# A change to a kernel

A Trainium2 kernel in Tile. Each change is traced through the code before it is run; then its result is given, and at the end why.

## The inputs

From the reference program:

~~~python
D_MODEL = 1024
BATCH = 1
SEQ = 256
DEPTH = 2
GRID_W = 64
CTX_LEN = 256
HEAD_DIM = 64
BRANCH_WIDTH = 512
N_BRANCH = 3
SGU_GROUPS = 4
SGU_GROUP_DIM = BRANCH_WIDTH // SGU_GROUPS
SGU_CHUNK = 128
SWA_Q_HEADS = BRANCH_WIDTH // HEAD_DIM
SWA_KV_HEADS = 2
SWA_GROUP = SWA_Q_HEADS // SWA_KV_HEADS
SWA_WINDOW = 128
SWA_BLOCK = 128
ROPE_BASE = 10000.0
GLA_HEADS = 4
GLA_DK = 64
GLA_DV = BRANCH_WIDTH // GLA_HEADS
GLA_RANK = 16
GLA_NORMALIZER = 16.0
GLA_CHUNK = 64
FFN_DIM = 4 * D_MODEL
EPS = 1e-6
IN_SPLITS = (
    BRANCH_WIDTH, BRANCH_WIDTH,
    SWA_Q_HEADS * HEAD_DIM, SWA_KV_HEADS * HEAD_DIM, SWA_KV_HEADS * HEAD_DIM,
    GLA_HEADS * GLA_DK, GLA_HEADS * GLA_DK, BRANCH_WIDTH, BRANCH_WIDTH,
    GLA_RANK, GLA_RANK,
    N_BRANCH * D_MODEL,
)
IN_DIM = sum(IN_SPLITS)
kernel_name = 'hybrid_gated_dit_block'
_first_inputs = setup_inputs
_narrow_inputs = setup_inputs
~~~

The reference program's inputs, by name, type and shape:

~~~text
x: float32 [1, 256, 1024]
c: float32 [1, 1024]
ctx: float32 [1, 256, 1024]
c_ctx: float32 [1024]
w_ada: float32 [2, 1024, 6144]
b_ada: float32 [2, 6144]
w_in: float32 [2, 1024, 6432]
q_norm: float32 [2, 64]
k_norm: float32 [2, 64]
sink: float32 [2, 8]
sgu_norm: float32 [2, 512]
w_sgu: float32 [2, 4, 128, 128]
b_sgu: float32 [2, 4, 128]
w_gate_f: float32 [2, 16, 256]
b_gate_f: float32 [2, 256]
w_gate_b: float32 [2, 16, 256]
b_gate_b: float32 [2, 256]
gla_norm: float32 [2, 128]
w_br: float32 [2, 3, 512, 1024]
w_o: float32 [2, 1024, 1024]
w_ff1: float32 [2, 1024, 4096]
w_ff2: float32 [2, 4096, 1024]
~~~

## The kernel

This version passes the check below. Parts that the changes do not touch are left out, as marked.

~~~python
import numpy as np
import concourse.bacc as bacc
import concourse.bass as bass
import concourse.tile as tile
from concourse import mybir
from concourse.bass_utils import run_bass_kernel_spmd
from concourse.masks import make_identity
F32 = mybir.dt.float32
F32R = mybir.dt.float32r
BF16 = mybir.dt.bfloat16
U8 = mybir.dt.uint8
AF = mybir.ActivationFunctionType
ALU = mybir.AluOpType
AX = mybir.AxisListType
P = 128
D = 1024
KT = D // P
SEQ = 256
DEPTH = 2
HD = 64
NH = 8
NKV = 2
BW = 512
FF = 4096
GRID_W = 64
EPS = 1e-6
CONST_GELU = float(np.sqrt(2.0 / np.pi))
# ... lines 28 to 70 stand in the diff
    parts = []
    for l in range(DEPTH):
        win = w["w_in"][l]
        mats = {"w_in": win, "w_ada": w["w_ada"][l], "w_o": w["w_o"][l],
                "w_ff1": w["w_ff1"][l], "w_ff2": w["w_ff2"][l],
                "w_kvz": np.concatenate([win[:, C_KB:C_KB + 256], win[:, C_Z:C_Z + 32]], 1)}
        for s in layer_chunks(l):
            if s[0] == "B":
                _, m, c0, n, kk = s
                a = mats[m][kk * P:(kk + 2) * P, c0:c0 + n].reshape(2, P, n).transpose(1, 0, 2)
            elif s[0] == "A":
                _, m, r0, c0 = s
                a = mats[m][r0:r0 + D, c0:c0 + P].reshape(KT, P, P).transpose(1, 0, 2)
            else:
                _, b, n2 = s
# ... lines 86 to 88 left out
def ada_tasks(l):
    if l == 0:
        return [(0, n, (0, 1)) for n in range(16, 48)]
    return [(1, n, (0, 1) if n < 16 else (0,)) for n in range(48)]
def shape_constants():
# ... lines 94 to 112 left out
    same = (m // 64) == (ll // 64)
    mi = m % 64
    li = ll % 64
    tri = np.zeros((6, P, P), np.float32)
    tri[TRI_D1F] = same * ((mi <= li) * 1.0 - (mi <= 32) * 1.0)
    tri[TRI_D1B] = same * ((mi >= li) * 1.0 - (mi >= 31) * 1.0)
    tri[TRI_LF] = same * (mi <= li)
    tri[TRI_LB] = same * (mi >= li)
    tri[TRI_D2F] = same * (mi > li)
    tri[TRI_D2B] = same * (mi < li)
    tri /= 16.0
    ind = ((i // 64) == np.arange(2)[None, :]) / 16.0
# ... lines 125 to 137 stand in the diff
    def pools(self, st):
        tc = self.tc
        sb = lambda name, bufs: st.enter_context(tc.tile_pool(name=name, bufs=bufs))
        ps = lambda name, bufs: st.enter_context(
            tc.tile_pool(name=name, bufs=bufs, space=bass.MemoryType.PSUM))
        self.cp = sb("const", 1)
# ... lines 144 to 149 stand in the diff
        self.psc = ps("psc", 2)
    def big(self, shape, dt=F32, name="big"):
# ... lines 152 to 157 stand in the diff
        return self.pmm.tile([P, 512], F32, tag="mm", name="mm")
    def sm_bank(self):
        return self.psm.tile([P, 512], F32, tag="sm", name="sm")
    def sc_bank(self):
        return self.psc.tile([P, 512], F32, tag="sc", name="sc")
# ... lines 163 to 168 left out
        self.bg = []
        self.bg_rate = 0.0
        self.bg_acc = 0.0
    def emit_chunk(self):
# ... lines 173 to 175 left out
        raw = self.wp.tile([P, 1024], F32, tag="raw", bufs=4, name="raw")
        src = self.a["wpk"][self.offs[i]:self.offs[i + 1]].rearrange("(p n) -> p n", p=P)
        nc.sync.dma_start(raw[:, :n], src)
        hi = self.wp.tile([P, 1024], F32R, tag="whi", name="whi")
        lo = self.wp.tile([P, 1024], F32R, tag="wlo", name="wlo")
# ... lines 181 to 184 left out
    def chunk(self, spec):
        i = self.used
        assert self.specs[i] == spec, (self.specs[i], spec)
        self.used += 1
        while self.emitted < min(i + 1 + SPLIT_AHEAD, len(self.specs)):
            self.emit_chunk()
        self.bg_acc += self.bg_rate
        while self.bg_acc >= 1.0 and self.bg:
            self.bg.pop(0)()
            self.bg_acc -= 1.0
        return self.split.pop(i)
    def mm(self, out, lhsT, rhs, start, stop, **kw):
        self.nc.tensor.matmul(out, lhsT, rhs, start=start, stop=stop, **kw)
    def split_hl(self, hi, lo, src):
        self.nc.scalar.copy(hi, src)
# ... lines 200 to 218 stand in the diff
        nc, cp, a = self.nc, self.cp, self.a
        self.ident = cp.tile([P, P], F32, name="ident")
        make_identity(nc, self.ident)
        self.identb = cp.tile([P, P], BF16, name="identb")
        nc.vector.tensor_copy(self.identb, self.ident)
        self.ones = cp.tile([P, P], F32, name="ones")
# ... lines 225 to 244 stand in the diff
    def layer_params(self, l):
        nc, cp, a = self.nc, self.cp, self.a
        pb = cp.tile([P, 648], F32, tag="parb", name="parb")
        nc.sync.dma_start(pb, a["par_b"][l].partition_broadcast(P))
        pf = cp.tile([P, 5], F32, tag="parf", name="parf")
        nc.sync.dma_start(pf, a["par_f"][l])
        self.qg, self.kg = pb[:, 0:64], pb[:, 64:128]
        self.sink, self.bsgu = pb[:, 128:136], pb[:, 136:648]
        self.sgain = pf[:, 0:4]
        self.nsink = cp.tile([P, 8], F32, tag="nsink", name="nsink")
        nc.vector.tensor_scalar(self.nsink, self.sink, -1.0, None, op0=ALU.mult)
# ... lines 256 to 278 stand in the diff
        nc.vector.tensor_scalar(thv, thv, 0.5, None, op0=ALU.mult)
        self.csil = cp.tile([P, KT, 4], F32R, name="csil")
        self.split_hl(self.csil[:, :, 0:2], self.csil[:, :, 2:4], thv)
        self.sil = cp.tile([P, 2, D], F32, name="sil")
        nc.scalar.dma_start(self.sil, a["cond"].partition_broadcast(P))
    def cond_rows(self):
        nc = self.nc
        for c in range(2):
            th = self.wp.tile([P, D], F32, tag="raw", bufs=4, name="silt")
            nc.scalar.activation(th, self.sil[:, c], AF.Tanh, scale=0.5)
            nc.vector.scalar_tensor_tensor(th, th, 1.0, self.sil[:, c], op0=ALU.add, op1=ALU.mult)
# ... lines 290 to 301 stand in the diff
                        self.mm(ps[:4, :], self.csil[:, k, :], w[:, kk * 512:(kk + 1) * 512],
# ... lines 303 to 317 stand in the diff
        else:
            nc.vector.tensor_tensor(o, r, b, op=ALU.add)
            if part == 2:
                nc.vector.tensor_scalar(o, o, 0.5, None, op0=ALU.mult)
    def ada_task(self, l, n, conds):
        nc = self.nc
# ... lines 324 to 360 stand in the diff
    def proj_b(self, mat, c0, n, h, tts, sub=None):
        ps = {t: self.mm_bank() for t in tts}
        for kc in range(4):
            hi, lo = self.chunk(("B", mat, c0, n, 2 * kc))
            for t in tts:
                f = 0 if sub is None or t not in sub else sub[t]
                for kk in range(2):
                    k = 2 * kc + kk
                    hh = h[0][k // 4][:, k % 4, t * P:(t + 1) * P]
                    hl = h[1][k // 4][:, k % 4, t * P:(t + 1) * P]
                    wh = hi[:, kk * n + f:(kk + 1) * n]
                    wl = lo[:, kk * n + f:(kk + 1) * n]
                    o = ps[t][:, f:n]
                    self.mm(o, hh, wh, k == 0, False)
# ... lines 375 to 389 stand in the diff
        lat = tt < 2
        kvz = self.tr(name="kvz")
        nc.scalar.copy(kvz[:, :288], ps[:, :288])
        k3 = kvz[:, 0:128].rearrange("p (h d) -> p h d", h=2)
        sq = self.tr(name="ksq")
        nc.scalar.activation(sq[:, :128], kvz[:, 0:128], AF.Square)
        ss = self.small(2, "kss")
# ... lines 397 to 404 stand in the diff
            nc.scalar.copy(KS[:, :, 0, u, :].bitcast(F32R), kn)
        for u in range(2):
            nc.vector.tensor_tensor(KS[:, :, 1, u, :], kn, KS[:, :, 0, u, :], op=ALU.subtract)
        pt = self.sm_bank()
        for v in range(2):
            for x in range(2):
                c = (v * 2 + x) * P
                nc.tensor.transpose(pt[:, c:c + P], KS[:, v, x].rearrange("p u d -> p (u d)"), self.ident)
        nc.scalar.copy(KTt[:, :, tt * P:(tt + 1) * P], pt.rearrange("p (a t) -> p a t", a=4))
        v3 = kvz[:, 128:256].rearrange("p (h d) -> p h d", h=2)
        self.split_hl(V[:, tt, :, 0:HD], V[:, tt, :, HD:2 * HD], v3)
        if zT is not None:
# ... lines 417 to 465 stand in the diff
        nk = 512 - k0
        kcs = list(range(k0 // P, 4))
        for hp in range(4):
            kv = hp // 2
            Pt = self.tp.tile([P, 2, 512], F32, tag="t4k", bufs=4, name="Pt")
            mx = self.small(2, "mx")
            Ss = []
            for u in range(2):
# ... lines 474 to 476 left out
                self.mm(o, QT[:, h], KTt[:, kv * 2, k0:512], True, False)
                self.mm(o, QT[:, h], KTt[:, kv * 2 + 1, k0:512], False, not lat)
                if lat:
                    mc = 1 if tt == 0 else 0
# ... lines 481 to 486 stand in the diff
            lsum = self.small(2, "lsum")
# ... lines 488 to 501 stand in the diff
                    self.mm(pt[:, kc * P:(kc + 1) * P], Pt[:, u, kc * P:(kc + 1) * P], dg, True, True)
                src = pt[:, k0:512].rearrange("p (c t) -> p c t", t=P)
                hi = PT[:, 0, kcs[0]:4, u]
                lo = PT[:, 1, kcs[0]:4, u]
# ... lines 506 to 518 left out
    def sgu(self, l, h, tts):
        nc = self.nc
        nt = len(tts) * P
        vn = self.big([P, 4, 4, P], name="vn")
# ... lines 523 to 529 stand in the diff
            r = self.rstd(ss, 4, 1.0 / P, 4 * EPS, "v")
            nc.vector.tensor_tensor(vn[:, t], g.rearrange("p (g d) -> p g d", g=4),
# ... lines 532 to 543 stand in the diff
                self.bsgu[:, j * P:(j + 1) * P].unsqueeze(1).to_broadcast([P, len(tts), P]),
                op0=ALU.mult, op1=ALU.add)
# ... lines 546 to 553 stand in the diff
        self.mm(pl, zT[:, tt * P:(tt + 1) * P], self.wg, True, True)
        ab = self.tr(name="gab")
        nc.scalar.activation(ab, pl, AF.Abs)
        nc.scalar.activation(ab, ab, AF.Exp, scale=-1.0)
        nc.scalar.activation(ab, ab, AF.Ln, bias=1.0)
        nc.vector.scalar_tensor_tensor(ab, pl, 0.0, ab, op0=ALU.min, op1=ALU.subtract)
        gh = self.tp.tile([P, 512], F32R, tag="t2k", name="gh")
        gl = self.tp.tile([P, 512], F32R, tag="t2k", name="gl_")
        self.split_hl(gh, gl, ab)
        def cums(which):
            ps = self.sc_bank()
            pv = ps.rearrange("p (h r d) -> p h r d", h=4, r=2)
            for r in range(2):
                tr = self.tri[:, which + r]
# ... lines 568 to 584 left out
        if full:
# ... lines 586 to 594 left out
            for i in range(3):
                pt = self.sm_bank()
# ... lines 597 to 638 left out
    def gla_stream(self, l, s, qk, v, zT, full, fin):
        nc = self.nc
        F, B = slice(0, 64), slice(64, 128)
# ... lines 642 to 645 left out
            Ast, qinT = [self.tp.tile([P, 2, 512], F32, tag="t4k", bufs=4, name=f"gla{i}") for i in "AQ"]
# ... lines 647 to 658 left out
        for i in range(4):
            cf, cb = i, 3 - i
            f, _ = E(cf)
            _, b = E(cb)
# ... lines 663 to 670 left out
        for ci in range(2):
            tt = s * 2 + ci
            o = self.sc_bank()
            for hh in range(4):
                cs = slice(hh * P, (hh + 1) * P)
# ... lines 676 to 680 left out
            sq = self.tr(name="osq")
            nc.scalar.activation(sq, o, AF.Square)
            ss = self.small(4, "oss")
            nc.vector.tensor_reduce(ss, sq.rearrange("p (h d) -> p h d", h=4), axis=AX.X, op=ALU.add)
            r = self.rstd(ss, 4, 1.0 / P, 64 * EPS, "o")
            nc.vector.tensor_tensor(Ast[:, ci].rearrange("p (h d) -> p h d", h=4),
                                    o.rearrange("p (h d) -> p h d", h=4),
                                    r.unsqueeze(2).to_broadcast([P, 4, P]), op=ALU.mult)
        return Ast
    def gla_out(self, l, h, on, tts):
        nc = self.nc
# ... lines 692 to 699 stand in the diff
        for t in tts:
# ... lines 701 to 707 stand in the diff
                                           s2[:, :, ts], op0=ALU.mult, op1=ALU.mult)
            self.split_hl(C[0][:, :, ts], C[1][:, :, ts], cv)
        return C
# ... lines 711 to 722 stand in the diff
                nc.vector.scalar_tensor_tensor(mg, th[:, :nt], 1.0, pp[:, :nt], op0=ALU.add, op1=ALU.mult)
            else:
                nc.vector.scalar_tensor_tensor(th[:, :nt], th[:, :nt], 1.0, pp[:, :nt],
                                               op0=ALU.add, op1=ALU.mult)
# ... lines 727 to 764 stand in the diff
            f = 256 if last and t >= 2 else 0
            nc.scalar.copy(qk[:, t, f:], ps[t][:, f:])
        v = self.big([P, 4, 512], name="v")
# ... lines 768 to 815 stand in the diff
            t = self.big([P, KT, SEQ], name="x")
            self.nc.sync.dma_start(t, self.a["xT"][s])
            x.append(t)
        return x
    def build(self, st):
        self.pools(st)
        self.start_stream()
# ... lines 823 to 836 stand in the diff
    xs = np.stack([w["x"][0], w["ctx"][0]], 0)
    cond = np.stack([w["c"][0], w["c_ctx"]], 0)
    wg = np.zeros((DEPTH, 33, 4, 2, HD), np.float32)
    for r, nm in enumerate("fb"):
# ... lines 841 to 875 left out
~~~

## The check

Each version is built for the chip and then run in the instruction-level simulator with its race detector on. The run must end, and the outputs must be finite and agree with the reference within bounds. A version can fail by a data race, a semaphore race, a deadlock, NaN or inf, wrong values, a read of memory that it has not written, or a refusal by the build. The simulator fills memory that was never written with NaN and refuses most reads of bytes that still belong to an earlier tile. Tile gives a tile its slot at its first write; tiles of one tag take their slots in the order in which the code first writes them, while other ready work may be reordered; a deadlock over slots is found when the kernel is built. The race detector takes semaphore waits and drains, with what follows from them, as order. Queue order serves between TensorE's matmuls and transposes, except in the row-tile case below; on another engine it does not order a compute instruction's write after an earlier compute instruction's read, whatever the distance. It also counts as data races, when nothing orders them, two engines on one PSUM bank and 32-partition quadrant, reads included; two matmuls from different row tiles of one tiling mode into one bank and quadrant; and two Pool instructions in which different Q7 cores both read or both write the same 16 partitions, the cores being counted from each operand's start partition. A wait on an engine's compute instruction covers its earlier compute instructions. Most reads of SBUF or PSUM bytes last written under another tensor's name are refused, padding included.

## Change 1, to the kernel above

~~~diff
--- before.py
+++ after.py
@@ -28,43 +28,53 @@
 C_U, C_VA, C_QB, C_KB, C_QC, C_KC, C_VC, C_RC, C_Z, C_G = (
     0, 512, 1024, 1536, 1792, 2048, 2304, 2816, 3328, 3360)
 SPLIT_AHEAD = 2
+BG_RATE = 0.8
 TRI_D1F, TRI_D1B, TRI_LF, TRI_LB, TRI_D2F, TRI_D2B = range(6)
 def layer_chunks(l):
     out = []
     def bgroup(mat, c0, n):
         for kk in range(0, KT, 2):
             out.append(("B", mat, c0, n, kk))
+    def agroup(mat, r0, ns):
+        for n in ns:
+            out.append(("A", mat, r0, n * P))
+    last = l == DEPTH - 1
     if l == 0:
-        for c0 in range(0, 2 * D, 512):
+        for c0 in ADA_START:
             bgroup("w_ada", c0, 512)
-    bgroup("w_kvz", 0, 288)
-    bgroup("w_in", C_QB, 512)
+    for mat, c0, n in QKV_ORDER[l]:
+        bgroup(mat, c0, n)
+    bgroup("w_in", C_QC, 512)
+    bgroup("w_in", C_VC, 512)
     bgroup("w_in", C_VA, 512)
-    for j in range(4):
-        out.append(("A", "w_in", 0, C_U + j * P))
+    agroup("w_in", 0, range(C_U // P, C_U // P + 4))
     def branch(b):
         for n in range(KT):
             out.append(("A", "w_in", 0, C_G + b * D + n * P))
             if n % 2 == 0:
                 out.append(("R", b, n // 2))
     branch(0)
-    bgroup("w_in", C_QC, 512)
-    bgroup("w_in", C_VC, 512)
     branch(1)
-    for j in range(4):
-        out.append(("A", "w_in", 0, C_RC + j * P))
+    agroup("w_in", 0, range(C_RC // P, C_RC // P + 4))
     branch(2)
-    for n in range(KT):
-        out.append(("A", "w_o", 0, n * P))
-    for g in ffn_order():
-        for j in range(8):
-            if g[0] == 1:
-                out.append(("A", "w_ff1", 0, (g[1] * 8 + j) * P))
+    for _ in range(1 if last else 2):
+        agroup("w_o", 0, range(KT))
+    for kind, g in FFN_ORDER:
+        if kind == 1:
+            if g == 0 and not last:
+                agroup("w_ff1", 0, range(LAT_FIRST))
+                agroup("w_ff1", 0, range(LAT_FIRST))
+                agroup("w_ff1", 0, range(LAT_FIRST, 8))
             else:
-                out.append(("A", "w_ff2", g[1] * D, j * P))
+                agroup("w_ff1", 0, range(g * 8, g * 8 + 8))
+        else:
+            for _ in range(2 if g == 3 and not last else 1):
+                agroup("w_ff2", g * D, range(KT))
     return out
-def ffn_order():
-    return [(1, 0), (1, 1), (2, 0), (1, 2), (2, 1), (1, 3), (2, 2), (2, 3)]
+FFN_ORDER = [(1, 0), (1, 1), (2, 0), (1, 2), (2, 1), (1, 3), (2, 2), (2, 3)]
+LAT_FIRST = 3
+ADA_START = (0, 1024, 512, 1536)
+QKV_ORDER = [[("w_kvz", 0, 288), ("w_in", C_QB, 512)], [("w_in", C_QB, 512), ("w_kvz", 0, 288)]]
 def chunk_cols(spec):
     return 2 * spec[3] if spec[0] == "B" else 1024
 def pack_weights(w):
@@ -125,13 +135,13 @@
     sel = np.stack([same & (mi <= li), same & (mi >= li)], 0)
     big = np.concatenate([
         m0, m1,
-        tri.transpose(1, 0, 2).reshape(P, -1),
         ind,
         sel.transpose(1, 0, 2).reshape(P, -1),
     ], 1).astype(np.float32)
     comb = np.array([[1, 0], [0, 1], [1, 0], [0, 1]], np.float32)
     return {"rope": np.ascontiguousarray(rope.astype(np.float32)),
-            "consts": np.ascontiguousarray(big), "comb": comb}
+            "consts": np.ascontiguousarray(big), "comb": comb,
+            "tri": np.ascontiguousarray(tri.transpose(1, 0, 2).reshape(P, -1))}
 class Builder:
     def __init__(self, tc, a):
         self.tc, self.nc, self.a = tc, tc.nc, a
@@ -144,6 +154,7 @@
         self.wp = sb("weights", 3)
         self.gp = sb("big", 13)
         self.tp = sb("trans", 6)
+        self.bp = sb("back", 4)
         self.sp = sb("small", 2)
         self.pmm = ps("pmm", 4)
         self.psm = ps("psm", 2)
@@ -152,6 +163,8 @@
         return self.gp.tile(shape, dt, tag="g8", name=name)
     def tr(self, n=512, name="t"):
         return self.tp.tile([P, n], F32, tag="t2k", name=name)
+    def trb(self, n=512, name="tb"):
+        return self.bp.tile([P, n], F32, tag="b2k", name=name)
     def small(self, n, name):
         return self.sp.tile([P, n], F32, tag="sm_" + name, name=name)
     def mm_bank(self):
@@ -200,19 +213,18 @@
         self.nc.vector.tensor_tensor(lo, src, hi.bitcast(F32), op=ALU.subtract)
     def rstd(self, ss, n, scale, eps, name):
         nc = self.nc
-        v = self.small(n, "v" + name)
-        nc.vector.tensor_scalar(v, ss, scale, eps, op0=ALU.mult, op1=ALU.add)
         r = self.small(n, "r" + name)
-        nc.gpsimd.tensor_tensor(r, v, self.mhalf[:, :n], op=ALU.pow)
+        nc.vector.tensor_scalar(r, ss, scale, eps, op0=ALU.mult, op1=ALU.add)
+        nc.gpsimd.tensor_tensor(r, r, self.mhalf[:, :n], op=ALU.pow)
         return r
     def gelu2(self, ps, n):
         nc = self.nc
-        x2 = self.tr(name="gx2")
+        x2 = self.trb(name="gx2")
         nc.scalar.activation(x2[:, :n], ps, AF.Square)
         nc.gpsimd.tensor_scalar(x2[:, :n], x2[:, :n], 0.044715, 1.0, op0=ALU.mult, op1=ALU.add)
         nc.vector.tensor_tensor(x2[:, :n], ps, x2[:, :n], op=ALU.mult)
         nc.scalar.activation(x2[:, :n], x2[:, :n], AF.Tanh, scale=CONST_GELU)
-        g = self.tr(name="gl")
+        g = self.trb(name="gl")
         nc.vector.scalar_tensor_tensor(g[:, :n], x2[:, :n], 1.0, ps, op0=ALU.add, op1=ALU.mult)
         return g
     def load_constants(self):
@@ -225,20 +237,17 @@
         nc.vector.memset(self.ones, 1.0)
         self.mhalf = cp.tile([P, 8], F32, name="mhalf")
         nc.vector.memset(self.mhalf, -0.5)
-        cst = self.big([P, 1282], name="cst")
+        cst = self.big([P, 514], name="cst")
         nc.scalar.dma_start(cst, a["consts"])
         self.maskb = cp.tile([P, 2, P], BF16, name="maskb")
         nc.vector.tensor_copy(self.maskb.rearrange("p a b -> p (a b)"), cst[:, 0:256])
-        self.tri = cp.tile([P, 6, P], F32R, name="tri")
-        nc.vector.tensor_copy(self.tri.rearrange("p a b -> p (a b)"), cst[:, 256:1024])
         self.ind = cp.tile([P, 2], F32R, name="ind")
-        nc.vector.tensor_copy(self.ind, cst[:, 1024:1026])
+        nc.vector.tensor_copy(self.ind, cst[:, 256:258])
         self.selm = cp.tile([P, 2, P], U8, name="selm")
-        nc.vector.tensor_copy(self.selm.rearrange("p a b -> p (a b)"), cst[:, 1026:1282])
+        nc.vector.tensor_copy(self.selm.rearrange("p a b -> p (a b)"), cst[:, 258:514])
         self.comb = cp.tile([4, 2], F32, name="comb")
         nc.scalar.dma_start(self.comb, a["comb"])
         self.zrow = []
-        self.ada_raw = [cp.tile([P, 2, 48], F32, name=f"ada_raw{l}") for l in range(DEPTH)]
         self.ada = [cp.tile([P, 2, 48], F32, name=f"ada{l}") for l in range(DEPTH)]
         self.bada = cp.tile([P, DEPTH, 48], F32, name="bada")
         nc.scalar.dma_start(self.bada, a["b_adaf"])
@@ -256,23 +265,22 @@
         self.ggain = cp.tile([P, 1], F32, tag="ggain", name="ggain")
         nc.vector.tensor_scalar(self.ggain, pf[:, 4:5], 0.5, None, op0=ALU.mult)
         self.ropeg = {}
+        ropeg = cp.tile([P, 2, 2, 2, HD], F32, tag="ph_w", name="ropeg")
         rope = self.tp.tile([P, 2, 2, HD], F32, tag="t2k", name="rope")
         nc.sync.dma_start(rope, a["rope"])
         for nm, g in (("q", self.qg), ("k", self.kg)):
-            t = cp.tile([P, 2, 2, HD], F32, tag="ropeg" + nm, name="ropeg" + nm)
+            t = ropeg[:, len(self.ropeg)]
             nc.vector.tensor_tensor(t.rearrange("p a b d -> p (a b) d"),
                                     rope.rearrange("p a b d -> p (a b) d"),
                                     g.unsqueeze(1).to_broadcast([P, 4, HD]), op=ALU.mult)
             self.ropeg[nm] = t
-        self.wg = cp.tile([33, 512], F32, tag="wg", name="wg")
-        nc.sync.dma_start(self.wg, a["wg"][l])
-        self.wsT = cp.tile([P, 4, P], F32, tag="wsT", name="wsT")
+        self.wsT = cp.tile([P, 4, P], F32, tag="ph_s", name="wsT")
         nc.sync.dma_start(self.wsT, a["wsT"][l])
     def cond_setup(self):
         nc, cp, a = self.nc, self.cp, self.a
-        cT = cp.tile([P, KT, 2], F32, name="cT")
+        cT = self.tr(name="cT")[:, :16].rearrange("p (k c) -> p k c", c=2)
         nc.sync.dma_start(cT, a["condT"])
-        th = self.small(16, "cth")
+        th = self.tr(name="cth")[:, :16]
         thv = th.rearrange("p (k c) -> p k c", c=2)
         nc.scalar.activation(thv, cT, AF.Tanh, scale=0.5)
         nc.vector.scalar_tensor_tensor(thv, thv, 1.0, cT, op0=ALU.add, op1=ALU.mult)
@@ -290,12 +298,10 @@
             nc.vector.tensor_scalar(self.sil[:, c], th, 0.5, None, op0=ALU.mult)
     def ada_start(self):
         nc = self.nc
-        out = self.sm_bank()
-        ov = out[:, :32].rearrange("p (n c) -> p n c", c=2)
-        for g in range(4):
+        for g, c0 in enumerate(ADA_START):
             ps = self.sc_bank()
             for kc in range(4):
-                hi, lo = self.chunk(("B", "w_ada", g * 512, 512, 2 * kc))
+                hi, lo = self.chunk(("B", "w_ada", c0, 512, 2 * kc))
                 for kk in range(2):
                     k = 2 * kc + kk
                     for q, w in enumerate((hi, lo)):
@@ -303,15 +309,23 @@
                                 start=(k == 0 and q == 0), stop=(k == KT - 1 and q == 1))
             rows = self.tp.tile([4, 512], F32, tag="t2k", name="adarow")
             nc.scalar.copy(rows, ps[:4, :])
+            if g % 2 == 0:
+                out = self.sm_bank()
+                ov = out[:, :16].rearrange("p (q n c) -> p q n c", q=2, c=2)
             for j in range(4):
-                self.mm(ov[:, g * 4 + j, :], rows[:, j * P:(j + 1) * P], self.comb, True, True)
-        nc.vector.tensor_copy(self.ada_raw[0][:, :, 0:16], ov.rearrange("p n c -> p c n"))
-        self.ada_finish(0, 0, 2)
-        self.ada_finish(0, 1, 2)
+                self.mm(ov[:, g % 2, j, :], rows[:, j * P:(j + 1) * P], self.comb, True, True)
+            if g % 2 == 1:
+                n0 = (g // 2) * 4
+                for q in range(2):
+                    o = self.ada[0][:, :, q * 8 + n0:q * 8 + n0 + 4]
+                    b = self.bada[:, 0, q * 8 + n0:q * 8 + n0 + 4].unsqueeze(1).to_broadcast([P, 2, 4])
+                    nc.vector.tensor_tensor(o, ov[:, q].rearrange("p n c -> p c n"), b, op=ALU.add)
+                    if q == 1:
+                        nc.vector.tensor_scalar(o, o, 1.0, None, op0=ALU.add)
     def ada_finish(self, l, part, nc_):
         nc = self.nc
         s = slice(part * 8, part * 8 + 8)
-        o, r = self.ada[l][:, :nc_, s], self.ada_raw[l][:, :nc_, s]
+        o = r = self.ada[l][:, :nc_, s]
         b = self.bada[:, l, s].unsqueeze(1).to_broadcast([P, nc_, 8])
         if part in (1, 4):
             nc.vector.scalar_tensor_tensor(o, r, 1.0, b, op0=ALU.add, op1=ALU.add)
@@ -324,37 +338,41 @@
         raw = self.wp.tile([P, D], F32, tag="raw", bufs=4, name="adaw")
         nc.sync.dma_start(raw, self.a["w_adaT"][l, n])
         for c in conds:
-            junk = self.tp.tile([P, D], BF16, tag="t2k", name="junk")
+            junk = self.bp.tile([P, D], BF16, tag="b2k", name="junk")
             nc.vector.scalar_tensor_tensor(junk, raw, 1.0, self.sil[:, c], op0=ALU.mult, op1=ALU.mult,
-                                           accum_out=self.ada_raw[l][:, c, n:n + 1])
+                                           accum_out=self.ada[l][:, c, n:n + 1])
         if n % 8 == 7:
             self.ada_finish(l, n // 8, len(conds))
-    def modulate(self, l, s, x, part, h):
+    def norm_start(self):
+        return self.sm_bank()
+    def norm_add(self, st, xk, k):
+        sq = self.bp.tile([P, SEQ], F32, tag="b1k", bufs=2, name="sq")
+        self.nc.scalar.activation(sq, xk, AF.Square)
+        for t in range(2):
+            self.mm(st[:, t:t + 1], sq[:, t * P:(t + 1) * P], self.ones[:, 0:1], k == 0 and t == 0,
+                    k == KT - 1, skip_group_check=True)
+    def norm_rows(self, st):
+        nc = self.nc
+        r = self.rstd(st[:, :2], 2, 1.0 / D, EPS, "n")
+        R = self.sm_bank()
+        for t in range(2):
+            dg = self.tp.tile([P, P], F32, tag="dg", bufs=2, name="dg")
+            nc.vector.tensor_scalar(dg, self.ident, r[:, t:t + 1], None, op0=ALU.mult)
+            self.mm(R[:, t * P:(t + 1) * P], self.ones, dg, True, True)
+        return R
+    def modulate(self, l, s, x, part, h, R, ks=range(KT)):
         nc = self.nc
         c0 = s * SEQ
         sc = self.ada[l][:, s, part * 8 + 8:part * 8 + 16]
         sh = self.ada[l][:, s, part * 8:part * 8 + 8]
-        sq = self.big([P, KT, SEQ], name="sq")
-        nc.scalar.activation(sq, x, AF.Square)
-        ssum = self.tr(name="ssum")
-        nc.vector.tensor_reduce(ssum[:, :SEQ], sq.rearrange("p k t -> p t k"), axis=AX.X, op=ALU.add)
-        st = self.sm_bank()
-        for t in range(2):
-            self.mm(st[:, t:t + 1], ssum[:, t * P:(t + 1) * P], self.ones[:, 0:1], True, True)
-        r = self.rstd(st[:, :2], 2, 1.0 / D, EPS, "n")
-        R = self.sm_bank()
-        for t in range(2):
-            dg = self.tp.tile([P, P], F32, tag="dg", bufs=4, name="dg")
-            nc.vector.tensor_scalar(dg, self.ident, r[:, t:t + 1], None, op0=ALU.mult)
-            self.mm(R[:, t * P:(t + 1) * P], self.ones, dg, True, True)
-        for k in range(KT):
-            t = self.tr(name="nt")
-            nc.vector.scalar_tensor_tensor(t[:, :SEQ], x[:, k, :], sc[:, k:k + 1], R[:, :SEQ],
+        for k in ks:
+            t = self.bp.tile([P, SEQ], F32, tag="b1k", bufs=2, name="nt")
+            nc.vector.scalar_tensor_tensor(t, x[:, k, :], sc[:, k:k + 1], R[:, :SEQ],
                                            op0=ALU.mult, op1=ALU.mult)
             hi = h[0][k // 4][:, k % 4, c0:c0 + SEQ]
             lo = h[1][k // 4][:, k % 4, c0:c0 + SEQ]
-            nc.scalar.activation(hi, t[:, :SEQ], AF.Identity, bias=sh[:, k:k + 1])
-            nc.vector.scalar_tensor_tensor(lo, t[:, :SEQ], sh[:, k:k + 1], hi.bitcast(F32),
+            nc.scalar.activation(hi, t, AF.Identity, bias=sh[:, k:k + 1])
+            nc.vector.scalar_tensor_tensor(lo, t, sh[:, k:k + 1], hi.bitcast(F32),
                                            op0=ALU.add, op1=ALU.subtract)
     def new_h(self, name):
         return [[self.big([P, 4, 512], F32R, name=f"{name}{p}{i}") for i in range(2)] for p in range(2)]
@@ -375,15 +393,18 @@
                     self.mm(o, hh, wl, False, False)
                     self.mm(o, hl, wh, False, k == KT - 1)
         return ps
-    def proj_a(self, spec, act, nt, nk=KT, off=0, w=None):
+    def proj_a(self, spec, act, c0, c1, nk=KT, off=0, w=None, ps=None):
         hi, lo = w if w is not None else self.chunk(spec)
-        ps = self.mm_bank()
+        if ps is None:
+            ps = self.mm_bank()
+        o = ps[:, c0:c1]
         for k in range(nk):
             xh, xl = act(k)
+            xh, xl = xh[:, c0:c1], xl[:, c0:c1]
             c = off + k * P
-            self.mm(ps[:, :nt], hi[:, c:c + P], xh, k == 0, False)
-            self.mm(ps[:, :nt], hi[:, c:c + P], xl, False, False)
-            self.mm(ps[:, :nt], lo[:, c:c + P], xh, False, k == nk - 1)
+            self.mm(o, hi[:, c:c + P], xh, k == 0, False)
+            self.mm(o, hi[:, c:c + P], xl, False, False)
+            self.mm(o, lo[:, c:c + P], xh, False, k == nk - 1)
         return ps
     def kv_prep(self, l, ps, tt, KTt, V, zT):
         nc = self.nc
@@ -397,8 +418,10 @@
         nc.vector.tensor_reduce(ss, sq[:, :128].rearrange("p (h d) -> p h d", h=2), axis=AX.X, op=ALU.add)
         r = self.rstd(ss, 2, 1.0 / HD, EPS, "k")
         nc.vector.tensor_tensor(k3, k3, r.unsqueeze(2).to_broadcast([P, 2, HD]), op=ALU.mult)
-        kn = self.head_rope(kvz[:, 0:128], sq[:, :256], 2, tt, "k") if lat else k3
-        if not lat:
+        kn = k3
+        if lat:
+            self.head_rope(kvz[:, 0:128], sq[:, :128], sq[:, 128:256], 2, tt, "k")
+        else:
             nc.vector.tensor_tensor(k3, k3, self.kg.unsqueeze(1).to_broadcast([P, 2, HD]), op=ALU.mult)
         KS = self.tr(name="KS").rearrange("p (v l u d) -> p v l u d", v=2, l=2, u=2)
         for u in range(2):
@@ -417,49 +440,41 @@
             pz = self.sm_bank()
             nc.tensor.transpose(pz[:32, :P], kvz[:, 256:288], self.ident)
             nc.vector.tensor_copy(zT[:32, tt * P:(tt + 1) * P], pz[:32, :P])
-    def head_rope(self, xn, tmp, nh, tt, nm):
-        nc = self.nc
-        n = nh * HD
-        x3 = xn.rearrange("p (h d) -> p h d", h=nh)
-        t1 = tmp[:, 0:n].rearrange("p (h d) -> p h d", h=nh)
-        t2 = tmp[:, n:2 * n].rearrange("p (h d) -> p h d", h=nh)
+    def head_rope(self, xn, t1, t2, nh, tt, nm):
+        nc = self.nc
         g = self.ropeg[nm]
-        nc.gpsimd.tensor_tensor(t1, x3, g[:, 0, tt].unsqueeze(1).to_broadcast([P, nh, HD]), op=ALU.mult)
-        nc.vector.tensor_tensor(t2, x3, g[:, 1, tt].unsqueeze(1).to_broadcast([P, nh, HD]), op=ALU.mult)
-        o = xn.rearrange("p (h s b d) -> p (h s) b d", h=nh, s=2, b=2)
-        a = tmp[:, 0:n].rearrange("p (h s b d) -> p (h s) b d", h=nh, s=2, b=2)
-        b = tmp[:, n:2 * n].rearrange("p (h s b d) -> p (h s) b d", h=nh, s=2, b=2)
+        hd = lambda t: t.rearrange("p (h d) -> p h d", h=nh)
+        rot = lambda t: t.rearrange("p (h s b d) -> p (h s) b d", h=nh, s=2, b=2)
+        nc.gpsimd.tensor_tensor(hd(t1), hd(xn), g[:, 0, tt].unsqueeze(1).to_broadcast([P, nh, HD]), op=ALU.mult)
+        nc.vector.tensor_tensor(hd(t2), hd(xn), g[:, 1, tt].unsqueeze(1).to_broadcast([P, nh, HD]), op=ALU.mult)
         for q in range(2):
-            nc.vector.tensor_tensor(o[:, :, q], a[:, :, q], b[:, :, 1 - q], op=ALU.add)
-        return x3
-    def q_prep(self, l, ps, tt, scr):
+            nc.vector.tensor_tensor(rot(xn)[:, :, q], rot(t1)[:, :, q], rot(t2)[:, :, 1 - q], op=ALU.add)
+    def q_prep(self, l, q, tt):
         nc = self.nc
         lat = tt < 2
-        q = self.tr(name="q")
-        nc.scalar.copy(q, ps)
-        tmp = self.tp.tile([P, 1024], F32, tag="t4k", bufs=4, name="qtmp")
-        nc.scalar.activation(tmp[:, :512], q, AF.Square)
+        t1, t2 = self.tr(name="qt1"), self.tr(name="qt2")
+        nc.scalar.activation(t1, q, AF.Square)
         ss = self.small(8, "qss")
-        nc.vector.tensor_reduce(ss, tmp[:, :512].rearrange("p (h d) -> p h d", h=8), axis=AX.X, op=ALU.add)
+        nc.vector.tensor_reduce(ss, t1.rearrange("p (h d) -> p h d", h=8), axis=AX.X, op=ALU.add)
         r = self.rstd(ss, 8, 1.0 / HD, EPS, "q")
         q3 = q.rearrange("p (h d) -> p h d", h=8)
         nc.vector.tensor_tensor(q3, q3, r.unsqueeze(2).to_broadcast([P, 8, HD]), op=ALU.mult)
         if lat:
-            self.head_rope(q, tmp, 8, tt, "q")
+            self.head_rope(q, t1, t2, 8, tt, "q")
         else:
             nc.vector.tensor_tensor(q3, q3, self.qg.unsqueeze(1).to_broadcast([P, 8, HD]), op=ALU.mult)
-        QS = self.tp.tile([P, 8, 2, HD], F32, tag="t4k", bufs=4, name="QS")
-        nc.scalar.copy(QS[:, :, 0].bitcast(F32R), q3)
-        nc.vector.tensor_tensor(QS[:, :, 1], q3, QS[:, :, 0], op=ALU.subtract)
         QT = self.tp.tile([P, 8, P], F32R, tag="t4k", bufs=4, name="QT")
-        for hf in range(2):
+        for hf, t in ((0, t1), (1, t2)):
+            hs = slice(hf * 4, hf * 4 + 4)
+            QS = t.rearrange("p (h l d) -> p h l d", h=4, l=2)
+            nc.scalar.copy(QS[:, :, 0].bitcast(F32R), q3[:, hs])
+            nc.vector.tensor_tensor(QS[:, :, 1], q3[:, hs], QS[:, :, 0], op=ALU.subtract)
             pt = self.sm_bank()
             for j in range(4):
-                nc.tensor.transpose(pt[:, j * P:(j + 1) * P],
-                                    QS[:, hf * 4 + j].rearrange("p l d -> p (l d)"), self.ident)
-            nc.scalar.copy(QT[:, hf * 4:hf * 4 + 4].rearrange("p h t -> p (h t)"), pt)
+                nc.tensor.transpose(pt[:, j * P:(j + 1) * P], QS[:, j].rearrange("p l d -> p (l d)"), self.ident)
+            nc.scalar.copy(QT[:, hs].rearrange("p h t -> p (h t)"), pt)
         return QT
-    def attention(self, l, tt, QT, KTt, V, BT):
+    def attention(self, l, tt, QT, KTt, V, BT, ahead=None):
         nc = self.nc
         lat = tt < 2
         k0 = 0 if lat else 256
@@ -481,6 +496,8 @@
                     self.mm(S[:, mc * P:(mc + 1) * P], self.identb, self.maskb[:, tt], False, True)
                 nc.vector.reduce_max(mx[:, u:u + 1], o, axis=AX.X)
                 Ss.append(o)
+            if hp == 1 and ahead is not None:
+                ahead()
             nm = self.small(2, "nm")
             nc.vector.scalar_tensor_tensor(nm, mx, -0.125, self.nsink[:, hp * 2:hp * 2 + 2],
                                            op0=ALU.mult, op1=ALU.min)
@@ -488,14 +505,14 @@
             for u in range(2):
                 nc.scalar.activation(Pt[:, u, k0:512], Ss[u], AF.Exp, bias=nm[:, u:u + 1], scale=0.125,
                                      accum_out=lsum[:, u:u + 1])
-            es = self.small(2, "es")
+            es = mx
             nc.vector.tensor_tensor(es, nm, self.sink[:, hp * 2:hp * 2 + 2], op=ALU.add)
             nc.scalar.activation(es, es, AF.Exp)
             nc.vector.tensor_tensor(lsum, lsum, es, op=ALU.add)
             nc.vector.reciprocal(lsum, lsum)
             PT = self.big([P, 2, 4, 2, P], F32R, name="PT")
             for u in range(2):
-                dg = self.tp.tile([P, P], F32, tag="dg", bufs=4, name="dgp")
+                dg = self.tp.tile([P, P], F32, tag="dg", bufs=2, name="dgp")
                 nc.vector.tensor_scalar(dg, self.ident, lsum[:, u:u + 1], None, op0=ALU.mult)
                 pt = self.sm_bank()
                 for kc in kcs:
@@ -523,7 +540,7 @@
         ps = self.proj_b("w_in", C_VA, 512, h, tts)
         for t in tts:
             g = self.gelu2(ps[t], 512)
-            sq = self.tr(name="vsq")
+            sq = self.trb(name="vsq")
             nc.scalar.activation(sq, g, AF.Square)
             ss = self.small(4, "vss")
             nc.vector.tensor_reduce(ss, sq.rearrange("p (g d) -> p g d", g=4), axis=AX.X, op=ALU.add)
@@ -532,12 +549,12 @@
                                     r.unsqueeze(2).to_broadcast([P, 4, P]), op=ALU.mult)
         A = [self.big([P, 4, 512], F32R, name=f"A{i}") for i in range(2)]
         for j in range(4):
-            pu = self.proj_a(("A", "w_in", 0, C_U + j * P), self.act_of(h, nt), nt)
+            pu = self.proj_a(("A", "w_in", 0, C_U + j * P), self.act_of(h), 0, nt)
             gu = self.gelu2(pu[:, :nt], nt)
             s = self.sm_bank()
             for t in tts:
                 self.mm(s[:, t * P:(t + 1) * P], vn[:, t, j], self.wsT[:, j], True, True)
-            w = self.tr(name="sw")
+            w = self.trb(name="sw")
             nc.vector.scalar_tensor_tensor(
                 w[:, :nt].rearrange("p (t q) -> p t q", q=P), s[:, :nt].rearrange("p (t q) -> p t q", q=P),
                 self.sgain[:, j:j + 1],
@@ -546,8 +563,8 @@
             nc.vector.scalar_tensor_tensor(w[:, :nt], w[:, :nt], 0.5, gu[:, :nt], op0=ALU.mult, op1=ALU.mult)
             self.split_hl(A[0][:, j, :nt], A[1][:, j, :nt], w[:, :nt])
         return A
-    def act_of(self, h, nt):
-        return lambda k: (h[0][k // 4][:, k % 4, :nt], h[1][k // 4][:, k % 4, :nt])
+    def act_of(self, h):
+        return lambda k: (h[0][k // 4][:, k % 4], h[1][k // 4][:, k % 4])
     def gla_tile(self, l, tt, ci, qk, v, zT, full, E, dec, Ast, qinT):
         nc = self.nc
         pl = self.sc_bank()
@@ -692,8 +709,8 @@
         nt = len(tts) * P
         s2 = self.big([P, 4, 512], name="s2")
         for j in range(4):
-            pr = self.proj_a(("A", "w_in", 0, C_RC + j * P), self.act_of(h, nt), nt)
-            th = self.tr(name="rth")
+            pr = self.proj_a(("A", "w_in", 0, C_RC + j * P), self.act_of(h), 0, nt)
+            th = self.trb(name="rth")
             nc.scalar.activation(th[:, :nt], pr[:, :nt], AF.Tanh, scale=0.5)
             nc.vector.scalar_tensor_tensor(s2[:, j, :nt], th[:, :nt], 1.0, pr[:, :nt], op0=ALU.add, op1=ALU.mult)
         C = [self.big([P, 4, 512], F32R, name=f"C{i}") for i in range(2)]
@@ -701,7 +718,7 @@
             pt = self.sm_bank()
             for hh in range(4):
                 nc.tensor.transpose(pt[:, hh * P:(hh + 1) * P], on[t // 2][:, t % 2, hh * P:(hh + 1) * P], self.ident)
-            c = self.tr(name="cout")
+            c = self.trb(name="cout")
             cv = c.rearrange("p (h t) -> p h t", h=4)
             ts = slice(t * P, (t + 1) * P)
             nc.vector.scalar_tensor_tensor(cv, pt.rearrange("p (h t) -> p h t", h=4), self.ggain[:, 0:1],
@@ -711,12 +728,12 @@
     def merge(self, l, b, h, br, nt, merged, m):
         nc = self.nc
         for n in range(KT):
-            pg = self.proj_a(("A", "w_in", 0, C_G + b * D + n * P), self.act_of(h, nt), nt)
+            pg = self.proj_a(("A", "w_in", 0, C_G + b * D + n * P), self.act_of(h), 0, nt)
             if n % 2 == 0:
                 w = self.chunk(("R", b, n // 2))
-            th = self.tr(name="gth")
+            th = self.trb(name="gth")
             nc.scalar.activation(th[:, :nt], pg[:, :nt], AF.Tanh, scale=0.5)
-            pp = self.proj_a(None, lambda k: (br[0][:, k, :nt], br[1][:, k, :nt]), nt, nk=4,
+            pp = self.proj_a(None, lambda k: (br[0][:, k], br[1][:, k]), 0, nt, nk=4,
                              off=(n % 2) * 512, w=w)
             mg = merged[n // 4][:, n % 4, :nt]
             if b == 0:
@@ -727,38 +744,32 @@
                 nc.gpsimd.tensor_tensor(mg, mg, th[:, :nt], op=ALU.add)
             if b == 2:
                 self.split_hl(m[0][n // 4][:, n % 4, :nt], m[1][n // 4][:, n % 4, :nt], mg)
-    def layer(self, l, x):
+    def layer(self, l, x, h):
         nc = self.nc
         last = l == DEPTH - 1
         tts = [0, 1] if last else [0, 1, 2, 3]
         streams = [0] if last else [0, 1]
         nt = len(tts) * P
-        self.layer_params(l)
-        h = self.new_h("h")
-        for s in (0, 1):
-            self.modulate(l, s, x[s], 0, h)
-        if l == 0:
-            x = None
-            self.cond_rows()
         KTt = self.big([P, 4, 512], F32R, name="KTt")
-        V = self.cp.tile([P, 4, 2, P], F32R, tag="V", name="V")
+        V = self.cp.tile([P, 4, 2, P], F32R, tag="ph_r", name="V")
         zT = self.cp.tile([33, 512], F32, tag="zT", name="zT")
         nc.vector.memset(zT[32:33, :], 1.0)
-        ps = self.proj_b("w_kvz", 0, 288, h, [0, 1, 2, 3])
-        for t in range(4):
-            self.kv_prep(l, ps[t], t, KTt, V, zT)
+        Q4 = self.big([P, 4, 512], name="Q4")
         BT = self.big([P, 4, 512], name="BT")
-        ps = self.proj_b("w_in", C_QB, 512, h, tts)
+        for mat, c0, n in QKV_ORDER[l]:
+            if mat == "w_kvz":
+                ps = self.proj_b(mat, c0, n, h, [0, 1, 2, 3])
+                for t in range(4):
+                    self.kv_prep(l, ps[t], t, KTt, V, zT)
+            else:
+                ps = self.proj_b(mat, c0, n, h, tts)
+                for t in tts:
+                    nc.scalar.copy(Q4[:, t], ps[t])
+        QT = {tts[0]: self.q_prep(l, Q4[:, tts[0]], tts[0])}
+        def prep(t):
+            QT[t] = self.q_prep(l, Q4[:, t], t)
         for t in tts:
-            QT = self.q_prep(l, ps[t], t, None)
-            self.attention(l, t, QT, KTt, V, BT)
-        Bo = [self.big([P, 4, 512], F32R, name=f"B{i}") for i in range(2)]
-        for s in streams:
-            cs = slice(s * SEQ, s * SEQ + SEQ)
-            self.split_hl(Bo[0][:, :, cs], Bo[1][:, :, cs], BT[:, :, cs])
-        A = self.sgu(l, h, tts)
-        merged = [self.big([P, 4, 512], name=f"mg{i}") for i in range(2)]
-        self.merge(l, 0, h, A, nt, merged, None)
+            self.attention(l, t, QT[t], KTt, V, BT, (lambda: prep(t + 1)) if t + 1 in tts else None)
         qk = self.big([P, 4, 512], name="qk")
         ps = self.proj_b("w_in", C_QC, 512, h, [0, 1, 2, 3], sub={2: 256, 3: 256} if last else None)
         for t in range(4):
@@ -768,48 +779,84 @@
         ps = self.proj_b("w_in", C_VC, 512, h, [0, 1, 2, 3])
         for t in range(4):
             nc.scalar.copy(v[:, t], ps[t])
-        fin = self.cp.tile([P, 512], F32, tag="fin", name="fin")
+        A = self.sgu(l, h, tts)
+        fin = self.cp.tile([P, 512], F32, tag="ph_s", name="fin")
+        self.wg = self.cp.tile([33, 512], F32, tag="ph_w", name="wg")
+        nc.sync.dma_start(self.wg, self.a["wg"][l])
+        trif = self.tp.tile([P, 6 * P], F32, tag="t4k", bufs=4, name="trif")
+        nc.sync.dma_start(trif, self.a["tri"])
+        self.tri = self.cp.tile([P, 6, P], F32R, tag="ph_r", name="tri")
+        nc.vector.tensor_copy(self.tri.rearrange("p a b -> p (a b)"), trif)
         on = {}
         on[1] = self.gla_stream(l, 1, qk, v, zT, not last, fin)
         on[0] = self.gla_stream(l, 0, qk, v, zT, True, fin)
+        if l == 0:
+            self.bg_rate = BG_RATE
+        merged = [self.big([P, 4, 512], name=f"mg{i}") for i in range(2)]
+        self.merge(l, 0, h, A, nt, merged, None)
+        Bo = [self.big([P, 4, 512], F32R, name=f"B{i}") for i in range(2)]
+        for s in streams:
+            cs = slice(s * SEQ, s * SEQ + SEQ)
+            self.split_hl(Bo[0][:, :, cs], Bo[1][:, :, cs], BT[:, :, cs])
         self.merge(l, 1, h, Bo, nt, merged, None)
         C = self.gla_out(l, h, on, tts)
         m = self.new_h("m")
         self.merge(l, 2, h, C, nt, merged, m)
         if x is None:
             x = self.load_x()
-        for n in range(KT):
-            ps = self.proj_a(("A", "w_o", 0, n * P), self.act_of(m, nt), nt)
-            for s in streams:
-                nc.vector.scalar_tensor_tensor(x[s][:, n], ps[:, s * SEQ:(s + 1) * SEQ],
-                                               self.ada[l][:, s, 16 + n:17 + n], x[s][:, n],
-                                               op0=ALU.mult, op1=ALU.add)
         h2 = self.new_h("h2")
         for s in streams:
-            self.modulate(l, s, x[s], 3, h2)
+            cs = slice(s * SEQ, s * SEQ + SEQ)
+            st = self.norm_start()
+            for n in range(KT):
+                ps = self.proj_a(("A", "w_o", 0, n * P), self.act_of(m), cs.start, cs.stop)
+                nc.vector.scalar_tensor_tensor(x[s][:, n], ps[:, cs], self.ada[l][:, s, 16 + n:17 + n],
+                                               x[s][:, n], op0=ALU.mult, op1=ALU.add)
+                self.norm_add(st, x[s][:, n], n)
+            self.modulate(l, s, x[s], 3, h2, self.norm_rows(st))
         f = {}
-        for kind, g in ffn_order():
+        hn = None
+        for kind, g in FFN_ORDER:
             if kind == 1:
-                f[g] = [[self.big([P, 4, 512], F32R, name=f"f{p}{i}") for i in range(2)] for p in range(2)]
+                f[g] = self.new_h("f")
+                spec = lambda j: ("A", "w_ff1", 0, (g * 8 + j) * P)
+                lat = {}
+                if g == 0 and not last:
+                    for j in range(LAT_FIRST):
+                        lat[j] = self.proj_a(spec(j), self.act_of(h2), 0, SEQ)
                 for j in range(8):
-                    ps = self.proj_a(("A", "w_ff1", 0, (g * 8 + j) * P), self.act_of(h2, nt), nt)
-                    r = self.tr(name="ffr")
+                    if j in lat:
+                        ps = self.proj_a(spec(j), self.act_of(h2), SEQ, 2 * SEQ, ps=lat[j])
+                    else:
+                        ps = self.proj_a(spec(j), self.act_of(h2), 0, nt)
+                    r = self.trb(name="ffr")
                     nc.scalar.activation(r[:, :nt], ps[:, :nt], AF.Relu)
                     hi = f[g][0][j // 4][:, j % 4, :nt]
                     lo = f[g][1][j // 4][:, j % 4, :nt]
                     nc.scalar.activation(hi, r[:, :nt], AF.Square)
                     nc.gpsimd.tensor_tensor(r[:, :nt], r[:, :nt], r[:, :nt], op=ALU.mult)
                     nc.vector.tensor_tensor(lo, r[:, :nt], hi.bitcast(F32), op=ALU.subtract)
-            else:
+                continue
+            final = g == 3
+            if final and not last:
+                hn = self.new_h("h")
+                self.layer_params(l + 1)
+            for ss in ([[0], [1]] if final and not last else [streams]):
+                st = self.norm_start() if hn is not None else None
                 for n in range(KT):
-                    ps = self.proj_a(("A", "w_ff2", g * D, n * P), self.act_of(f[g], nt), nt)
-                    for s in streams:
+                    ps = self.proj_a(("A", "w_ff2", g * D, n * P), self.act_of(f[g]),
+                                     ss[0] * SEQ, (ss[-1] + 1) * SEQ)
+                    for s in ss:
                         nc.vector.scalar_tensor_tensor(x[s][:, n], ps[:, s * SEQ:(s + 1) * SEQ],
                                                        self.ada[l][:, s, 40 + n:41 + n], x[s][:, n],
                                                        op0=ALU.mult, op1=ALU.add)
-                    if last and g == 3:
+                    if hn is not None:
+                        self.norm_add(st, x[ss[0]][:, n], n)
+                    if final and last:
                         nc.sync.dma_start(self.a["out"][n * P:(n + 1) * P, :], x[0][:, n])
-        return x
+                if hn is not None:
+                    self.modulate(l + 1, ss[0], x[ss[0]], 0, hn, self.norm_rows(st))
+        return x, hn
     def load_x(self):
         x = []
         for s in range(2):
@@ -823,14 +870,25 @@
         self.cond_setup()
         x = self.load_x()
         self.load_constants()
+        h = self.new_h("h")
+        Rs, Rb = [], self.tr(name="Rb")
+        for s in (0, 1):
+            stat = self.norm_start()
+            for k in range(KT):
+                self.norm_add(stat, x[s][:, k], k)
+            R = self.norm_rows(stat)
+            self.nc.scalar.copy(Rb[:, s * SEQ:(s + 1) * SEQ], R[:, :SEQ])
+            Rs.append(Rb[:, s * SEQ:(s + 1) * SEQ])
         self.ada_start()
-        t0, t1 = ada_tasks(0), ada_tasks(1)
-        self.bg = [(lambda t=t: self.ada_task(*t)) for t in t0 + t1]
-        self.bg_rate = len(self.bg) / 130.0
-        x = self.layer(0, x)
-        while self.bg:
-            self.bg.pop(0)()
-        self.layer(1, x)
+        for ks in (range(0, 4), range(4, 8)):
+            for s in (0, 1):
+                self.modulate(0, s, x[s], 0, h, Rs[s], ks)
+        self.cond_rows()
+        self.layer_params(0)
+        self.bg = [(lambda t=t: self.ada_task(*t)) for t in ada_tasks(0) + ada_tasks(1)]
+        x, h = self.layer(0, None, h)
+        assert not self.bg
+        self.layer(1, x, h)
 def device_inputs(w):
     w = {k: np.asarray(v, dtype=np.float32) for k, v in w.items()}
     f = np.ascontiguousarray
~~~

### Trace

1. Hunks in order.
- `layer_chunks` gets a new chunk order, with `BG_RATE`, `ADA_START` and `QKV_ORDER`.
- `consts` shrinks to 514 columns and `"tri"` becomes a new input.
- New pool `back` with tags `b2k` (4 slots) and `b1k` (2 slots).
- `rstd` and `es` work in place; `gelu2`, `vsq`, `sw`, `rth`, `cout`, `gth`, `ffr` and `junk` move to `b2k`.
- `ada_raw` is removed. Const tags are shared, one slot each: `ph_w` (ropeg, wg), `ph_s` (wsT, fin), `ph_r` (V, tri).
- `ada_start` takes one `sm` bank per pair of groups.
- `modulate` is split into `norm_start`, `norm_add` and `norm_rows`; `dg` drops to 2 slots.
- `proj_a` takes a column range; `head_rope` and `q_prep` are rewritten; `attention` gains `ahead`.
- `layer` and `build` are reordered.

2. Input `a["tri"]`. It is returned by `shape_constants`; the lines that declare DRAM inputs are left out.

3. Does chunk order match the calls? Layer 0 issues ada 16, kvz 4, QB 4, QC 4, VC 4, VA 4, U 4, branch 0 and 1 at 12 each, RC 4, branch 2 at 12, w_o 16, then the FFN. `layer` calls them in that order, with ff1 g0 as j 0..2, then 0..2 and 3..7, and ff2 g3 twice. The assert in `chunk` holds.

4. Background tasks: 32 + 48 = 80. The rate starts after the GLA streams. The remaining chunks are 12+12+4+12+16 = 56, plus FFN 11+8·6+16 = 75, total 131; at 0.8 that allows 104 pops, so `assert not self.bg` holds. Task k runs near chunk 1.25k.
- Parts 2, 3 and 4 are tasks 1..24, done by chunk 30; w_o begins at chunk 41.
- Part 5 is done at task 32, about chunk 40.
- Layer 1 parts 0 and 1 are done at task 48, about chunk 60, before `modulate(l + 1, ...)`; all finish near chunk 100.
Each `ada` column is written by `accum_out` before `ada_finish` reads it in place.

5. `ada_start`. g=0 is c0=0 (shift 0..3), g=1 is c0=1024 (scale, n 8..11). With n0=0, q=0 writes columns 0..3 and q=1 writes 8..11 plus 1. For g=2,3 (512, 1536), n0=4 gives 4..7 and 12..15. This matches what `ada_finish` did for parts 0 and 1.

6. Does `norm_add` accumulate correctly? Only k=0, t=0 has start. The Trainium skill, "PSUM — Partial Sum Buffer", states that such a matmul clears the written-bits of the bank and that a later matmul overwrites where the bit is clear. So column 1 is overwritten at k=0 and accumulated after. Both matmuls span 128 partitions, and `st` owns its bank. In `proj_a` with `ps=lat[j]`, the second start clears bits over columns 0..255, but that group is finished and the data stay. With LAT_FIRST=3, three of four `mm` banks are held and j=3 takes the fourth.

7. `sm` slots with `st`. Per stream, `st` holds one slot and `R` takes the other; no other `sm` tile is written in the w_o or ff2 loops. The next `st` waits for `rstd` of the previous one, which precedes it. In `build`, `R` is copied to `Rb` in SBUF at once, and `Rb` holds one of six `t2k` slots while `adarow` cycles through the rest.

8. `q_prep`. For tt ≥ 2, `t2` is first written by the hf=1 copy, which covers it with the subtract: l=0 and l=1 for 4 heads, 512 columns. `t1` is reused after the rope adds on the same tile, which Tile tracks. `QS` receives a write through `.bitcast(F32R)` on an F32 tile, the form used before. In `kv_prep`, the rope result lands in `kvz[:, 0:128]`, which is `k3`.

9. `ahead()` at hp=1. Live `t4k` tiles are QT[t], the hp=1 `Pt` (first written after `ahead`), and QT[t+1]: three of four. `q_prep` uses `sm` banks, each freed by its own copy. The lambda is called inside the same trip, so `t` is current. The bank behind `S` is in lines left out. The smalls `qss` and `rq` are separate tags from `mx`.

10. Shared const tags. `wg` waits for the last `ropeg` reader in `q_prep`; `fin` waits for `wsT` readers in `sgu`; `tri` waits for `V` readers in attention. All precede in code. Layer 1's `ropeg`, `wsT` and `V` follow the GLA readers of layer 0. `parb` for layer 1 is loaded in ff2 g3, after the sink and `bsgu` reads. The `wg` DMA on the sync queue waits only on earlier code.

11. `t4k` in GLA. `trif` is freed by its copy. `Ast` of stream 1 stays live until `gla_out`, beside `Ast` and `qinT` of stream 0, as in the earlier order. Any other `t4k` users there would stand in lines left out.

12. `g8` slots, 13, counted in code order for layer 0.
- Attention: h 4, KTt, Q4, BT, PT; x was released after `modulate`.
- `sgu`: h 4, BT, qk, v, vn, A 2 = 10.
- GLA: h 4, BT, qk, v, A 2 = 9, leaving 4. The earlier order held h 4, Bo 2, merged 2, qk, v = 10.
- merge 2: h 4, merged 2, C 2, m 4 = 12.
- w_o: m 4, x 2, h2 4 = 10.
- FFN: x 2, h2 4, f0 4, then f1 needs 4, total 14. f0's release comes in (2,0), after (1,1). Is this new? The count is checked in step 13.

13. The same FFN order with x 2, h2 4 and two f sets stood in the passing code for layer 0 with 13 slots. At (1,1), f1[0][0] and f1[1][0] are written at j=0 (12 live), f1[0][1] at j=4 (13), and f1[1][1] would be the 14th. The stalled VectorE subtract holds `r` tiles; the (2,0) matmuls free f0, but they follow j=4..7 on TensorE. j=4..7 need four `mm` banks, freed by the Relu, and the Relu needs `ffr` tiles: j=4,5,6,7 all stay live, since each `lo` write waits on the missing slot. That takes four. The old `t2k` had six; `b2k` has exactly four.

14. Do `junk` tiles share those four? In code order, tag `b2k` is written ffr4, junk, ffr5, junk and so on, as chunks 72..75 still pop tasks. A `junk` is released by its own instruction. Live ffr4, ffr5, ffr6 leave one slot: junk takes and frees it, ffr7 takes it, giving four held. The junk popped in (2,0) then has no slot until f0 frees, and f0 frees only after all eight n of (2,0). Those need chunks, whose `raw` tag is written in order with `adaw`. Tasks pop at about six of those eight chunks, and each `adaw` stays live until its junk is written. After four `adaw` tiles the four `raw` slots are full. With SPLIT_AHEAD 2, the chunk for n=7 is emitted at n=5's call. Before it come pops at n=0..4, about four. Chunks 76..80 give floor(0.8c): 60 at c=75 or 76, 61, 62, 63, 64 at c=80. Counting: 56+11 = 67, (1,1) is 68..75, (2,0) is 76..83. floor(0.8·75)=60, floor(0.8·80)=64 (rounding may give 63). With four pops at 77..80, the emit at c=81 finds no `raw` slot.

15. Correction for rounding: repeated addition of 0.8 may shift a pop by one chunk. In exact arithmetic the accumulator reaches 1.0 every fifth chunk; in floats 0.8+0.8−1 = 0.6000000000000001 and the drift stays upward, reaching at least 1.0, so four pops stand. Also the pop at c=75 precedes ffr7 and clears.

16. Weighing. The cycle runs: chunk 83 needs `raw`, held by four `adaw`, which need `junk` in `b2k`, held by ffr4..7, which need the 14th `g8` slot, freed only after chunk 83's matmuls. This is new and should be found at build. A space refusal is possible: `back` adds 10 KiB against savings near 9 KiB, and the total cannot be formed. The forecast is a slot deadlock.

Verdict before the run: it deadlocks (chance of passing: 14 in 100).

### Result

The version deadlocked.

~~~text
DeadlockException: Deadlock detected!
Tile wg_9508 (needed by I-9509, InstDMACopy from kernel.py::785) is waiting for a slot of tag 'ph_w' of pool 'const' (bufs=1); all of that tag's slots are held by ropeg_7485.
Tile f11_5695 (needed by I-5893, InstTensorTensor from kernel.py::838) is waiting for a slot of tag 'g8' of pool 'big' (bufs=13); all of that tag's slots are held by f00_5265, f00_5692, f01_5266, f01_5693, f10_5267, f10_5694, f11_5268, h200_4526, h201_4527, h210_4528, h211_4529, x_4522, x_4524.
Tile junk_6055 (needed by I-6056, InstTensorScalarPtr from kernel.py::342) is waiting for a slot of tag 'b2k' of pool 'back' (bufs=4); all of that tag's slots are held by ffr_5889, ffr_5929, ffr_5969, ffr_6009.
Tile raw_6196 (needed by I-6197, InstDMACopy from kernel.py::191) is waiting for a slot of tag 'raw' (without tag= or offset=, a tile's tag is its name) of pool 'weights' (bufs=4); all of that tag's slots are held by adaw_6053, adaw_6090, adaw_6127, adaw_6164.
If the tiles on a line above must be live at the same time, raise bufs= for their tag or give some of them another tag.
  line 930, in kernel: build_program(nc, arrays)
  line 924, in build_program: with tile.TileContext(nc) as tc:
~~~

## Trying a fix

Steps 13 to 16 found it: `f11_5695` lacks a `g8` slot, so ffr_5889, 5929, 5969 and 6009 fill `b2k`; `junk_6055` waits, four `adaw` fill `raw`, and `raw_6196` starves. `wg_9508` is layer 1 work behind it. Only `junk` must leave `b2k`.

~~~diff
--- before.py
+++ after.py
@@ -339,5 +339,5 @@
         nc.sync.dma_start(raw, self.a["w_adaT"][l, n])
         for c in conds:
-            junk = self.bp.tile([P, D], BF16, tag="b2k", name="junk")
+            junk = self.tp.tile([P, D], BF16, tag="t2k", name="junk")
             nc.vector.scalar_tensor_tensor(junk, raw, 1.0, self.sil[:, c], op0=ALU.mult, op1=ALU.mult,
                                            accum_out=self.ada[l][:, c, n:n + 1])
~~~

Between the GLA streams and layer 1, the printed `t2k` users besides `junk` are only `rope`, so `junk` frees `adaw`, (2,0) gets its weights and f0 goes. The four `ffr` tiles then fit `b2k`, also at (1,2) and (1,3). No space is added. What remains is a fault the deadlock hid: a race or wrong value in the reordered code. A pass is more likely than not. Chance of passing: 72 in 100.

The patched version passed the check.

The pass confirms that moving `junk` to `t2k` breaks the cycle; the patched version was not run on a chip. "Only `junk` must leave `b2k`" is too strong: by the same count `ffr` could go back to `t2k` instead. That was not run.

This cures the fault for the check and adds no order between engines. It gives up one part of the change, the move of `junk`. The `g8` overshoot stays, harmless here.

## Why change 1 failed

The rule comes from the message: a tile waits while all `bufs` slots of its tag are held, so holders that wait in turn for that tile's successors close a cycle.

The kernel before the change had the same `g8` overshoot in the FFN. It was safe because `ffr` and `junk` drew on the six slots of `t2k`: four parked `ffr` tiles left two for `junk`, and the `w_ada` rows kept leaving `raw`.

On a chip. The build stops while the instructions are being ordered, so no program exists and nothing reaches a chip.

The trace in hindsight. Steps 13 and 14 decided it, and step 16 names the cycle that the message prints. The recount agrees: `(1, 1)` at chunks 68..75, `(2, 0)` at 76..83, pops at 77..80, and chunk 83 emitted at call 81.

The space doubt of step 16 is settled, since the patched version keeps every pool's size. It also keeps the shared tags of step 10 and the `norm_add` flags of step 6.

Steps 2, 9 and 11 rested on left-out lines. Step 8 leaned on "the form used before".

To carry over. When a change moves tiles to a tag with fewer slots, check whether some other tag already overshoots its `bufs` and depends on those tiles staying parked. Then count whether background tasks that share the smaller tag can still finish and free the weight slots that the releasing matmuls need.
